# A change to a kernel

A Trainium2 kernel in raw Bass. Each change is traced through the code before it is run; then its result is given, and at the end why.

## The inputs

From the reference program:

~~~python
D_MODEL = 1024
BATCH = 1
SEQ = 512
DEPTH = 1
CHUNK = 64
D_MIX = D_MODEL
HEAD_DIM = 64
D_RWKV = D_MIX // 2
D_SB = D_MIX - D_RWKV
H_RWKV = D_RWKV // HEAD_DIM
H_SB = D_SB // HEAD_DIM
DECAY_LORA = 64
ICLR_LORA = 64
GATE_LORA = 128
VRES_LORA = 32
C_RWKV = 3 * D_RWKV + DECAY_LORA + ICLR_LORA + GATE_LORA
C_IN = C_RWKV + 3 * D_SB
SB_BLOCK = 128
N_EXPERTS = 32
TOP_K = 4
D_FF_EXPERT = D_MODEL
SWIGLU_ALPHA = 1.702
SWIGLU_LIMIT = 7.0
MOE_BLOCK = 128
NORM_EPS = 1e-6
GN_EPS = 1e-5 * HEAD_DIM
L2_EPS = 1e-12
CONV_WIDTH_A = D_MODEL // 2
CONV_K = 3
N_HEADS = 8
N_KV_GROUPS = 2
HEADS_PER_GROUP = N_HEADS // N_KV_GROUPS
ATTN_WIDTH = N_HEADS * HEAD_DIM
KV_WIDTH = N_KV_GROUPS * HEAD_DIM
CMP_BLOCK = 32
CMP_STRIDE = 16
SEL_BLOCK = 64
N_SEL = 16
WINDOW = 512
Q_BLOCK = 128
N_NSA_BRANCH = 3
ROPE_THETA = 10000.0
D_FF = 2816
N_MERGE = 2
EPS = 1e-6
NEG = -1e30
FORCE = 1e9
IN_COLS = sum(SPLIT_SIZES)
_drawn_inputs = setup_inputs
def setup_inputs(seed=0):
    out = dict(first_inputs(seed))
    for name, value in second_inputs(seed + 1).items():
        if name != "x":
            out[name + "_2"] = value
    return out
def setup_inputs(seed=0):
    import zlib
    import numpy as np
    out = dict(_drawn_inputs(seed))
    spreads = {}
    factors = {'norm1_g': 4.444,
     'decay_up': 2.854,
     'iclr_a0': 3.349,
     'k_k': 15.176,
     'lnx_w': 29.619,
     'lnx_b': 28.436,
     'q_norm_g': 6.024,
     'k_norm_g': 8.0,
     'sb_out_g': 18.217,
     'router_b': 15.018,
     'exp_b1': 8.0,
     'exp_b2': 25.41,
     'norm1_g_2': 3.165,
     'q_norm_g_2': 34.812,
     'k_norm_g_2': 34.208,
     'cmp_k_pe_2': 23.743,
     'cmp_v_pe_2': 33.072,
     'norm2_g_2': 15.36,
     'ffn_conv_b_2': 22.551,
     'norm2_g': 4.672}
    for name, (base, spread) in spreads.items():
        noise = np.random.default_rng([zlib.crc32(name.encode()), seed]).standard_normal(out[name].shape)
        drawn = base * np.exp(spread * noise) if base else spread * noise
        out[name] = jnp.asarray(drawn.astype(out[name].dtype))
    for name, factor in factors.items():
        out[name] = (out[name] * factor).astype(out[name].dtype)
    return out
~~~

## The kernel

This version passes the check below. Parts that the changes do not touch are left out, as marked.

~~~python
from contextlib import ExitStack
import numpy as np
import concourse.bass as bass
from concourse import mybir
ALU = mybir.AluOpType
ACT = mybir.ActivationFunctionType
AX = mybir.AxisListType
F32 = mybir.dt.float32
I32 = mybir.dt.int32
U32 = mybir.dt.uint32
BF16 = mybir.dt.bfloat16
P = 128
T = 512
D = 1024
KD = D // P
NT = T // P
# ... lines 17 to 19 left out
TOP_K = 4
# ... lines 21 to 37 left out
SLOTS = 6
QT4 = 4
SG = 32
GROUPS = 3
CAP = GROUPS * SG
MAX_PASS = -(-T // CAP)
# ... lines 44 to 126 left out
WIN = dict(lora=(1536, [12, 13]), k=(512, [4, 5, 6, 7]), r=(0, [0, 1, 2, 3]), q=(1792, [14, 15, 16, 17]), sk=(2304, [18, 19, 20, 21]),
# ... lines 128 to 153 left out
    before = [[("gu", KF - 5, 3)] * 2, [("gu", KF - 3, 3)] * 2, [("fd", 0, 7), ("fd", 0, 3)], [("fd", 1, 7), ("fd", 1, 3)]]
# ... lines 155 to 170 left out
HALF = T // 2
# ... lines 172 to 177 left out
def program(nc, a, out):
# ... lines 179 to 223 left out
    with ExitStack() as ctx:
        def sb(name, shape, dt=F32):
            return ctx.enter_context(nc.sbuf_tensor(name, shape, dt))
        def sem(name):
            return ctx.enter_context(nc.semaphore(name))
        ring = sb("ring", [P, SLOTS * MAX_CHUNK])
        xT = sb("xT", [P, KD, T])
        hT = sb("hT", [P, KD, T])
# ... lines 232 to 235 left out
        attn = sb("attn", [P, 320])
        mod = sb("mod", [P, 48])
        gain = sb("gain", [P, KD])
        small = sb("small", [P, 132])
        psum = ctx.enter_context(nc.psum_tensor("psum", [P, 8 * T], F32))
        bank = [psum[:, i * T:(i + 1) * T] for i in range(8)]
# ... lines 242 to 246 left out
        def A(i, n=1):
            return arena[:, i * T:(i + n) * T]
        def R(i, n=1):
            return ring[:, i * T:(i + n) * T]
        ident = const("ident")
        ones = const("ones")
# ... lines 253 to 282 left out
        h2_out, rows_in, y_out, idx_used, y_free = (sem(n) for n in ("h2_out", "rows_in", "y_out", "idx_used", "y_free"))
        b1_in, w1_free, w2_free = (sem(n) for n in ("b1_in", "w1_free", "w2_free"))
        oh_ready, idx_mm, idx_f, idx_sb, gx_sb, glu_ready, lin_ready, sig_ready, act_ready = (sem(n) for n in (
            "oh_ready", "idx_mm", "idx_f", "idx_sb", "gx_sb", "glu_ready", "lin_ready", "sig_ready", "act_ready"))
        aT_sb, ye_sb = (sem(n) for n in ("aT_sb", "ye_sb"))
        rows_ready, mix_mm, sum_ready, choice_chain, passed = (sem(n) for n in (
# ... lines 289 to 295 stand in the diff
        x2_ready, sums_ready = sem("x2_ready"), sem("sums_ready")
# ... lines 297 to 303 stand in the diff
        cmp_mm, hid_sb, gate_chain = (sem(n) for n in ("cmp_mm", "hid_sb", "gate_chain"))
        gate_done = sem("gate_done")
        mg_ready, conv_ready, silu_ready, out_sent = (sem(n) for n in ("mg_ready", "conv_ready", "silu_ready", "out_sent"))
        zs = lambda m, n=1: A(m, n)
        q_sb, k_sb = A(14, 4).rearrange("p (c t) -> p c t", c=4), A(18, 4).rearrange("p (c t) -> p c t", c=4)
# ... lines 309 to 326 left out
        start_decay = attn[:, 128:144].rearrange("p (c k) -> p c k", c=4)
        hflat = hT[:, :, :].rearrange("p k t -> p (k t)")
# ... lines 329 to 335 left out
        LOW = [packed(hflat[:, g * T:(g + 1) * T]) for g in range(NT)]
        L21 = [packed(hflat[:, (4 + g) * T:(5 + g) * T]) for g in range(NT)]
# ... lines 338 to 341 left out
        am_first = hflat[:, 0:6 * T].rearrange("p (h n) -> p h n", h=NH)
        am_second = [x.rearrange("p (h n) -> p h n", h=4) for x in (A(28, 3), A(0, 3))]
        AM = lambda k, h: am_first[:, h, :] if k % 2 == 0 else am_second[h // 4][:, h % 4, :]
        W_sb = hflat[:, 6 * T:7 * T]
        U_sb = hflat[:, 7 * T:8 * T]
# ... lines 347 to 350 left out
        yvar, ystd, ovar, ostd = (attn[:, 32 * i:32 * i + 32] for i in range(4))
# ... lines 352 to 364 left out
        XR = A(0, 2)[:, 0:GROUPS * 256].rearrange("p (g n) -> p g n", g=GROUPS)
# ... lines 366 to 368 left out
        wide = lambda i: A(i, 2)[:, 0:GROUPS * 256].rearrange("p (s n) -> p s n", s=GROUPS)
# ... lines 370 to 372 left out
        aT2 = A(10, 2)[:, 0:GROUPS * 256]
        aT2k = aT2.rearrange("p (s t c i) -> p s t c i", s=GROUPS, t=QT4, c=2)
# ... lines 375 to 377 left out
        OH_ID = A(22)[:, 256:320].bitcast(BF16)[:, 0:NT * 2 * GROUPS].rearrange("p (t g i) -> p t g i", t=NT, g=GROUPS)
        SLOT_GROUP = A(23)[:, 0:136].rearrange("p (t e) -> p t e", t=NT)
        SLOT_IN = A(23)[:, 136:272].rearrange("p (t e) -> p t e", t=NT)
        hid_psum = lambda first: psum[:, first * T:(first + GROUPS) * T].rearrange("p (s i n) -> p s i n", s=GROUPS, i=2)
# ... lines 382 to 384 left out
        GATE_T = A(26)
        LAST_SRC = [A(i).rearrange("p (t n) -> p t n", t=NT) for i in (24, 25, 27)]
        LAST_GATE = small[:, 96:96 + NT * GROUPS].rearrange("p (t s) -> p t s", t=NT)
        LAST_AT = [A(14), A(15), hflat[:, 5 * T:6 * T]]
        logits_T = A(27)[:, 0:P]
# ... lines 390 to 399 stand in the diff
        SEL = route[:, 128:256].rearrange("p (t e) -> p t e", t=NT)
        GATE = route[:, 256:384].rearrange("p (t e) -> p t e", t=NT)
        GTMP = route[:, 384:416]
        POS = route[:, 416:416 + 4 * 34].rearrange("p (t e) -> p t e", t=NT)
        TOPV = route[:, 552:584].rearrange("p (t e) -> p t e", t=NT)
# ... lines 405 to 414 left out
        slot_token = small[:, 8:8 + GROUPS].bitcast(U32)
        slot_f = small[:, 0:GROUPS]
        choice_at = small[:, 48:64]
        choice_in = small[:, 64:80]
        choice_gate = small[:, 80:96]
# ... lines 420 to 444 left out
        first_sum = lambda m: A(28)[:, m % 2 * HALF:(m % 2 + 1) * HALF]
        second_sum = lambda m: A(29)[:, m % 2 * HALF:(m % 2 + 1) * HALF]
        third_sum = lambda m: A(30)[:, m % 2 * HALF:(m % 2 + 1) * HALF]
        late_up = lambda m: A(31)[:, m % 2 * HALF:(m % 2 + 1) * HALF]
        h_sum = lambda i: R(32 + 2 * i, 2).rearrange("p (k t) -> p k t", k=4)
        h_part = lambda k, t: hT[:, 4 * k:4 * k + 4, t * HALF:(t + 1) * HALF]
        w_sum = lambda m, i: R(40 + 4 * (m % 2) + i).rearrange("p (k n) -> p k n", k=4)
        nsa_gate = attn[:, 0:96].rearrange("p (t g) -> p t g", t=NT)
# ... lines 453 to 471 left out
        place2, total = {}, [16 * sum(v == s for v in slot_of.values()) for s in range(SLOTS)]
        last_in = {}
        before = {}
# ... lines 475 to 532 left out
        def sb_part(first, kt):
            x, lo = ((0, 0), (1, 0), (2, 0), (1, 384))[kt]
# ... lines 535 to 569 left out
        def _(sp):
            sp.dma_start(vec[:, :], a["vecs"]).then_inc(tables_in, 16)
            sp.dma_start(u_pos[:, :], a["positions"]).then_inc(tables_in, 16)
            sp.dma_start(xT[:, :, :], a["xT"]).then_inc(x_in, 16)
# ... lines 574 to 576 left out
            for (kind, i), s, after in loads:
# ... lines 578 to 587 left out
                lo = 512 * i if kind == "ada" else WIN[i][0]
# ... lines 589 to 627 left out
            sp.wait_ge(rows_in, 16 * GROUPS)
            load_w2(0, 0)
            sp.wait_ge(lin_ready, 1)
            for q in range(QT4):
                sp.dma_start(B2[q * EXPERTS:(q + 1) * EXPERTS, :], a["exp_b2"][0][:, q * 256:(q + 1) * 256]).then_inc(moe_in, 16)
            sp.wait_ge(npass_ready, 1)
            passes = sp.value_load(n_pass[0:1, 0:1], min_val=1, max_val=MAX_PASS)
# ... lines 635 to 646 left out
            for r in range(TOP_K):
                sp.wait_ge(yr_last[r], passes * 16)
# ... lines 649 to 683 left out
            for q in range(KD // 2):
                tile_evacuated(sp, ("fd", q, 4))
                tile_evacuated(sp, ("fd", q, 5))
                sp.dma_start(o[:, 2 * q + 1, :], xT[:, 2 * q + 1, :]).then_inc(out_sent, 16)
                tile_evacuated(sp, ("fd", q, 3))
                tile_evacuated(sp, ("fd", q, 2))
                sp.dma_start(o[:, 2 * q, :], xT[:, 2 * q, :]).then_inc(out_sent, 16)
            sp.wait_ge(out_sent, 16 * KD)
        @block.gpsimd
        def _(pool):
# ... lines 694 to 696 left out
            for r in range(TOP_K):
# ... lines 698 to 705 left out
            passes = pool.value_load(n_pass[0:1, 0:1], min_val=1, max_val=MAX_PASS)
            pool.wait_ge(h2_out, 16 * NT)
            def gather(j, n):
# ... lines 709 to 711 left out
                for g in range(GROUPS):
# ... lines 713 to 715 left out
            def gathered(j, n):
                pool.wait_ge(rows_in, (j * TURNS + n) * (16 * GROUPS) + 16 * GROUPS)
                pool.sem_inc(idx_used, 1)
            def store(j, e):
                pool.wait_ge(ye_sb, j * EXPERTS + (e + 2))
                pool.sem_inc(pool_turn, 1)
                for q in range(QT4):
                    dst = y_rows[bass.ds(e, 1)][:, :, :, q * 256:(q + 1) * 256].rearrange("a s i n -> i (a s) n")
                    pool.dma_start(dst, Y[q * SG:(q + 1) * SG]).then_inc(y_out, 16)
# ... lines 725 to 727 left out
            y_rows = y_d.rearrange("(e s i) n -> e s i n", s=GROUPS, i=SG)
            with pool.Fori(0, passes) as j:
# ... lines 730 to 737 left out
                pool.wait_ge(rows_ready, j + 1)
                store(j, EXPERTS - 2)
                pool.wait_ge(aT_sb, j * EXPERTS + (EXPERTS + 1))
                stored(j, EXPERTS - 2)
                pool.sem_inc(idx_used, 1)
                pool.sem_inc(pool_turn, 1)
                for i in range(NT * TOP_K):
                    if i == 11:
# ... lines 746 to 752 stand in the diff
                        .then_inc(landed, 16)
                pool.wait_ge(passed, j + 1)
            pool.wait_ge(x2_ready, 1)
            for j, name in enumerate(("cmp_k_w1_2", "cmp_v_w1_2")):
                src = a[name][0].rearrange("(i d) n -> d i n", d=HD)
                for g in range(2):
                    pool.dma_start(cmp_w1[j][g * HD:(g + 1) * HD, :, :], src).then_inc(cw_in, 16)
            for j, name in enumerate(("cmp_k_w2_2", "cmp_v_w2_2")):
                pool.dma_start(cmp_w2[j * HD:(j + 1) * HD, :], a[name][0]).then_inc(cw_in, 16)
        @block.scalar
        def _(act):
# ... lines 764 to 772 left out
            def square(k):
                act.activation(hT[:, k, :], xT[:, k, :], ACT.Square).then_inc(sq_ready, 1)
            def root(stage):
                if stage != 2:
                    act.wait_ge(ss_done, SS_AT[stage])
                act.activation(root_q, bank[SS_BANK[stage]][:, 0:P], ACT.Sqrt, scale=1.0 / D, bias=eps(0)).then_inc(rs_ready, 1)
            def scale_shift(stage, shift):
                for k in range(KD):
                    act.wait_ge(scaled_ready, stage * (KD + 1) + k + 2)
                    act.activation(hT[:, k, :], hT[:, k, :], ACT.Identity, scale=gain[:, k:k + 1], bias=mod[:, shift + k:shift + k + 1])\
# ... lines 783 to 791 left out
            def take_mod(i):
                act.wait_ge(mod_part, i + 1)
                if i >= 2:
                    act.wait_ge(mod_mm, i - 1)
                act.activation(acc[i % 2], bank[MOD_BANK[i]][:, :], ACT.Copy).then_inc(ada_used, 1)
            def first_affine(ks, at):
                act.wait_ge(scaled_ready, at)
                for k in ks:
                    act.activation(hT[:, k, :], hT[:, k, :], ACT.Identity, scale=gain[:, k:k + 1], bias=mod[:, k:k + 1]).then_inc(h_ready, 1)
# ... lines 801 to 806 left out
            def scaled(m):
                act.wait_ge(filled, plan.at["z", m] + 1)
                act.activation(zs(m), bank[plan.bank(("z", m))][:, :], ACT.Copy, scale=omu[:, m:m + 1]).then_inc(z_scaled, 1)
# ... lines 810 to 813 left out
            def head_square(i):
                take(("z", NZ + i), A(NZ + i), ACT.Copy)
                tile_evacuated(act, ("z", NZ + i))
                act.activation(qk_sq(i), A(NZ + i), ACT.Square).then_inc(qk2_ready, 1)
# ... lines 818 to 833 left out
            for c in range(4):
                act.wait_ge(kk0_ready, c + 1)
                act.activation(nrm[:, c, :], kkT[:, c, :], ACT.Square).then_inc(kk2_ready, 1)
# ... lines 837 to 839 left out
            for c in range(4):
                if c == 2:
                    scaled(2)
                for k in range(NT):
                    act.activation(E2[:, c, k, :], E1[:, c, k, :], ACT.Exp, scale=DECAY_K, bias=nmids[:, c, k:k + 1])
                    act.activation(E1[:, c, k, :], E1[:, c, k, :], ACT.Exp, scale=-DECAY_K, bias=mids[:, c, k:k + 1]).then_inc(exp_ready, 1)
            act.activation(start_decay, mids, ACT.Exp)
            act.activation(small[:, 32:48], small[:, 0:16], ACT.Exp, scale=-1.0).then_inc(exp_ready, 1)
# ... lines 848 to 858 left out
            act.activation(qkr, bank[b][0:16, :], ACT.Sqrt, scale=eps(2)[0:16], bias=eps(3)[0:16]).then_inc(evac[b], 1)
# ... lines 860 to 881 left out
            for lv in range(6):
                for g in range(NT):
                    act.wait_ge(xn_mm, 2 * (lv * NT + g) + 2)
                    act.activation(X[g], packed(bank[2 * g + 1][:, :]), ACT.Copy).then_inc(x_sb, 1)
            for g in range(NT):
                act.wait_ge(inv_mm, 2 * NT + g + 1)
                act.activation(L21[g][HD:P, :, :], packed(bank[2 * g + 1][HD:P, :]), ACT.Copy).then_inc(inv_sb, 1)
            for g in range(NT):
                act.wait_ge(inv_mm, 3 * NT + g + 1)
                act.activation(XTF[g][0:HD, :, HD:P], packed(bank[2 * g][0:HD, :]), ACT.Copy, scale=-1.0).then_inc(inv_sb, 1)
# ... lines 892 to 909 left out
            def take_y(t):
                act.wait_ge(filled, plan.at["yT", t] + 1)
                src = bank[plan.bank(("yT", t))]
                for c in range(4):
                    ins = act.activation(mixT(c)[:, t * P:(t + 1) * P], src[:, c * P:(c + 1) * P], ACT.Identity,
                                         scale=col("lnx_w", c), bias=col("lnx_b", c))
# ... lines 916 to 918 left out
            for h in range(NH):
                if h == NH - 2:
                    act.wait_ge(var_ready, NT)
                    act.activation(ystd, yvar, ACT.Sqrt, scale=1.0 / HD, bias=eps(1)).then_inc(std_ready, 1)
# ... lines 923 to 933 left out
            act.activation(ostd, ovar, ACT.Sqrt, scale=1.0 / HD, bias=eps(0)).then_inc(std_ready, 1)
            for t in range(NT):
                act.wait_ge(filled, plan.at["oT", t] + 1)
                src = bank[plan.bank(("oT", t))]
                for c in range(4):
                    ins = act.activation(mixT(4 + c)[:, t * P:(t + 1) * P], src[:, c * P:(c + 1) * P], ACT.Copy,
                                         scale=col("sb_out_g", c))
# ... lines 941 to 948 left out
            for t in range(NT):
                for i in range(2):
                    take(("ht", t, i), h2_split[:, t, 4 * i:4 * i + 4], ACT.Copy,
# ... lines 952 to 954 left out
            act.activation(GATE_T, bank[b][:, :], ACT.Copy).then_inc(evac[b], 1)
            act.wait_ge(npass_ready, 1)
            passes = act.value_load(n_pass[0:1, 0:1], min_val=1, max_val=MAX_PASS)
            def load_b1(e):
                rows = a["exp_b1"][0][bass.ds(e, 1), :].rearrange("o (m q x) -> o q m x", q=QT4, x=64)
                for q in range(QT4):
                    act.dma_start(B1_ROWS[q * SG:q * SG + 1].rearrange("p (m x) -> p m x", x=64), rows[:, q]).then_inc(b1_in, 16)
            def expert(j, e):
                it = j * EXPERTS + e
                act.wait_ge(glu_ready, it + 1)
                act.activation(SGM, G, ACT.Sigmoid, scale=1.702).then_inc(sig_ready, 1)
            with act.Fori(0, passes) as j:
# ... lines 967 to 971 left out
                expert(j, EXPERTS - 1)
                act.wait_ge(w2_free, (j * EXPERTS + EXPERTS - 1) * (QT4 * KD) + 2 * QT4 * KD)
                act.wait_ge(y_free, (j * EXPERTS + EXPERTS - 1) + 1)
                act.activation(Y, psum[:, 3 * T:3 * T + GROUPS * 256].rearrange("p (s n) -> p s n", s=GROUPS), ACT.Copy).then_inc(ye_sb, 1)
                for s in range(GROUPS):
# ... lines 977 to 986 stand in the diff
                    f, lo = {1: (0, 0), 6: (0, HALF), 7: (1, HALF), 4: (1, 0)}[n]
                    key = ("qk", g, n)
                    take(key, qk_tile(g, f)[:, lo:lo + HALF], ACT.Copy, bank[plan.bank(key)][:, 0:HALF])
            act.wait_ge(stats_ready, 1)
            act.activation(nmax[:, 0:48], nmax[:, 0:48], ACT.Sqrt, scale=1.0 / HD, bias=eps(0)).then_inc(stats_rt, 1)
# ... lines 992 to 995 left out
            for c in range(2):
                take(("ac", c), yaT[:, c, :], ACT.Copy)
# ... lines 998 to 1000 left out
            def gate_step(g, n):
                key = ("mh", g, n)
                half = bank[plan.bank(key)][:, 0:HALF]
                low, high = slice(0, HALF), slice(HALF, T)
                if n in (1, 6):
                    take(key, gate_tile(g, 0)[:, low if n == 1 else high], ACT.Copy, half)
                elif n == 7:
                    take(key, gate_tile(g, 1)[:, high], ACT.Copy, half)
                elif n == 4:
                    take(key, gate_tile(g, 1)[:, low], ACT.Sigmoid, half)
# ... lines 1011 to 1016 left out
            def take_turned(j):
                for t in (2 * j, 2 * j + 1):
                    b = plan.bank(("qkT", t))
                    act.wait_ge(filled, plan.at["qkT", t] + 1)
                    act.activation(QT[:, :, t * P:(t + 1) * P], bank[b][:, :].rearrange("p (c q) -> p c q", c=4), ACT.Copy).then_inc(evac[b], 1)
                for t in (2 * j, 2 * j + 1):
                    b = plan.bank(("kkT", t))
                    act.wait_ge(filled, plan.at["kkT", t] + 1)
                    act.activation(A(14, 2).rearrange("p (b n) -> p b n", b=2)[:, :, t * P:(t + 1) * P],
                                   bank[b][:, 0:256].rearrange("p (b n) -> p b n", b=2), ACT.Copy).then_inc(evac[b], 1)
            for i, (g, n) in enumerate(GATE_PRODUCTS):
                if i == 7:
                    act.wait_ge(stats_ready, 2)
                    act.activation(cstat[0:N_CMP, 0:2], cstat[0:N_CMP, 0:2], ACT.Sqrt, scale=1.0 / HD, bias=eps(0)[0:N_CMP]).then_inc(stats_rt, 1)
                elif i == 14:
                    b = plan.bank(("kcT",))
                    act.wait_ge(filled, plan.at["kcT",] + 1)
                    act.activation(KcT, bank[b][:, 0:N_CMP], ACT.Copy).then_inc(evac[b], 1)
# ... lines 1035 to 1049 left out
            def take_compressed(t):
                act.wait_ge(co_mm, 2 * t + 2)
                act.activation(ybT[:, :, t * P:(t + 1) * P], bank[4 + t % 2][:, :].rearrange("p (c q) -> p c q", c=4), ACT.Copy).then_inc(co_sb, 1)
# ... lines 1053 to 1061 left out
            def turned(p):
                n = (p // 8 + 1) * P
                for g in range(2):
# ... lines 1065 to 1067 left out
                    act.activation(PTb[g][:, 0:n], bank[4 + g][:, 0:n], ACT.Copy).then_inc(pt_sb, 1)
# ... lines 1069 to 1123 left out
        def _(dve):
# ... lines 1125 to 1154 left out
            def add_product(m, n, dst, kept):
# ... lines 1156 to 1159 left out
                dve.tensor_tensor(dst, kept[0], bank[b][:, 0:HALF], ALU.add).then_inc(evac[b], 1)
# ... lines 1161 to 1166 left out
            def gated(m):
# ... lines 1168 to 1172 left out
                if m == KF - 1:
                    tile_evacuated(dve, key)
                    dve.tensor_tensor(actT(m)[:, 0:HALF], A(26 + m % 2)[:, 0:HALF], first_sum(m), ALU.mult).then_inc(h_ready, 1)
                else:
                    dve.wait_ge(filled, plan.at[key] + 1)
                    dve.tensor_tensor(actT(m)[:, 0:HALF], A(26 + m % 2)[:, 0:HALF], bank[b][:, 0:HALF], ALU.mult).then_inc(evac[b], 1)
# ... lines 1179 to 1234 left out
            def add_out(g, n):
# ... lines 1236 to 1242 left out
                dve.tensor_tensor(x, x, bank[b][:, 0:HALF], ALU.add).then_inc(evac[b], 1)
            def add_gate(g, n):
                f, lo, kept = {2: (0, 0, 1), 5: (1, HALF, 7), 3: (0, HALF, 6)}[n]
# ... lines 1246 to 1249 left out
                dve.tensor_tensor(x, x, bank[plan.bank(key)][:, 0:HALF], ALU.add).then_inc(evac[plan.bank(key)], 1)
# ... lines 1251 to 1268 left out
            def scale_tiles(stage):
                dve.wait_ge(ss_done, SPREAD_AT[stage])
                for k in range(KD):
                    dve.tensor_tensor(hT[:, k, :], xT[:, k, :], bank[SPREAD_BANK][:, :], ALU.mult).then_inc(scaled_ready, 1)
# ... lines 1273 to 1315 left out
            def first_gain(lo):
                dve.wait_ge(mod_mm, 2 if lo == 0 else 4)
# ... lines 1318 to 1556 left out
            for m in range(KD):
                b = plan.bank(("wo", m))
                dve.wait_ge(filled, plan.at["wo", m] + 1)
                dve.scalar_tensor_tensor(out=xT[:, m, :], in0=bank[b][:, :], scalar=mod[:, 16 + m:17 + m], in1=xT[:, m, :],
                                         op0=ALU.mult, op1=ALU.add).then_inc(evac[b], 1)
            dve.scalar_tensor_tensor(out=gain[:, :], in0=mod[:, 32:40], scalar=1.0, in1=vec[:, VEC_AT["norm2_g"]:VEC_AT["norm2_g"] + KD],
# ... lines 1563 to 1573 left out
            dve.tensor_tensor(TOPG, TOPV[:, :, 0:TOP_K], TOPV[:, :, 0:1].to_broadcast([P, NT, TOP_K]), ALU.subtract).then_inc(top_ready, 1)
# ... lines 1575 to 1579 left out
            for r in range(TOP_K):
# ... lines 1581 to 1590 left out
            link_to(dve.tensor_tensor(TOPG, TOPG, GSUM[:, :, None].to_broadcast([P, NT, TOP_K]), ALU.mult), route_ready)
# ... lines 1592 to 1601 left out
            link(dve.tensor_scalar(POS[:, :, 0:EXPERTS], POS[:, :, 0:EXPERTS], -1.0, None, ALU.add))
            dve.sem_inc(lin_ready, 1)
            dve.sem_inc(ye_sb, 1)
            dve.sem_inc(aT_sb, 1)
            dve.sem_inc(gx_sb, 1)
# ... lines 1607 to 1613 stand in the diff
                dve.stream_shuffle(B1_ALL, B1_ROWS, [0] * SG).then_inc(moe_chain, 1)
            def mark_slots(j, n):
                dve.wait_ge(idx_mm, j * LOOKS + n + 1)
                for t in range(NT):
                    dve.tensor_scalar(OH[:, t, :].rearrange("p (q s) -> p q s", q=QT4), const("iota", SG)[:, None, :].to_broadcast([P, QT4, SG]), SLOT_IN[:, t, bass.ds(n, 1)], None, ALU.is_equal)
                    ins = dve.scalar_tensor_tensor(out=OH_ID[:, t, :, :], in0=const("iota", GROUPS)[:, :, None].to_broadcast([P, GROUPS, 2]),
                                                   scalar=SLOT_GROUP[:, t, bass.ds(n, 1)], op0=ALU.is_equal, op1=ALU.mult,
                                                   in1=token[:, t, None, :].to_broadcast([P, GROUPS, 2]))
                ins.then_inc(oh_ready, 1)
            def split_slots(j):
                dve.tensor_scalar(SLOT_GROUP, POS, float(SG), None, ALU.is_ge).then_inc(choice_chain, 1)
                dve.wait_ge(choice_chain, j * CHOICE_LINKS + 1)
                dve.scalar_tensor_tensor(out=SLOT_GROUP, in0=POS, scalar=2.0 * SG, in1=SLOT_GROUP, op0=ALU.is_ge, op1=ALU.add).then_inc(choice_chain, 1)
                dve.wait_ge(choice_chain, j * CHOICE_LINKS + 2)
                dve.scalar_tensor_tensor(out=SLOT_IN, in0=SLOT_GROUP, scalar=-float(SG), in1=POS, op0=ALU.mult, op1=ALU.add).then_inc(choice_chain, 1)
                dve.wait_ge(choice_chain, j * CHOICE_LINKS + 3)
            def turn_rows(j, n):
                dve.wait_ge(rows_in, (j * TURNS + n) * (16 * GROUPS) + 16 * GROUPS)
                dve.wait_ge(w1_free, (j * EXPERTS + n) * (QT4 * KD) + QT4 * KD)
                dve.transpose(XG.rearrange("p k (g s) -> p g k s", g=GROUPS), XR.rearrange("p g (k r) -> p g k r", k=KD)).then_inc(gx_sb, 1)
            def look_up(j, n):
                i = j * LOOKS + n
                dve.wait_ge(idx_mm, i + 2)
                dve.tensor_reduce(slot_f, bank[7][:, 0:2 * GROUPS].rearrange("p (g i) -> p g i", g=GROUPS), AX.X, ALU.add).then_inc(idx_f, 1)
# ... lines 1638 to 1640 left out
            def activations(j, e, first=0):
# ... lines 1642 to 1645 left out
                half = lambda i: (hid_psum(first)[:, :, i, :], B1[:, None, i, :].to_broadcast([P, GROUPS, 256]))
                dve.tensor_tensor(G, *half(0), ALU.add).then_inc(moe_chain, 1)
                dve.wait_ge(moe_chain, it * LINKS + 2)
                dve.tensor_scalar(G, G, 7.0, None, ALU.min).then_inc(glu_ready, 1)
                dve.tensor_tensor(LIN, *half(1), ALU.add).then_inc(lin_ready, 1)
# ... lines 1651 to 1657 left out
            def turn_activations(j, e):
# ... lines 1659 to 1661 left out
                dve.transpose(aT2.rearrange("p (m c i) -> p m c i", c=2, i=SG), GT).then_inc(aT_sb, 1)
            def take_rows(j, e):
# ... lines 1664 to 1666 left out
                dve.tensor_copy(Y, psum[:, 3 * T:3 * T + GROUPS * 256].rearrange("p (s n) -> p s n", s=GROUPS)).then_inc(ye_sb, 1)
            by_tile = lambda x: x.rearrange("p (t r) -> p t r", t=NT)
            with dve.Fori(0, passes) as j:
# ... lines 1670 to 1681 left out
                for t in range(NT):
                    for r in range(TOP_K):
                        ins = dve.scalar_tensor_tensor(out=picks[:, t * TOP_K + r, :], in0=const("expert"), scalar=TOPF[:, t, r:r + 1],
                                                       in1=POS[:, t, 0:EXPERTS], op0=ALU.is_equal, op1=ALU.mult)
                ins.then_inc(choice_chain, 1)
                dve.wait_ge(choice_chain, j * CHOICE_LINKS + 4)
                dve.tensor_reduce(choice_at, picks, AX.X, ALU.add).then_inc(choice_chain, 1)
                dve.wait_ge(choice_chain, j * CHOICE_LINKS + 5)
                dve.tensor_scalar(by_tile(GTMP[:, 16:32]), TOPF[:, :, 0:TOP_K], EXPERTS - 2.0, float(CAP), ALU.min, ALU.mult)
                dve.tensor_scalar(choice_in, choice_at, 0.0, float(CAP - 1), ALU.max, ALU.min).then_inc(choice_chain, 1)
                dve.wait_ge(choice_chain, j * CHOICE_LINKS + 6)
                dve.tensor_tensor(GTMP[:, 0:NT * TOP_K], GTMP[:, 16:32], choice_in, ALU.add)
                dve.tensor_tensor(choice_gate, choice_in, choice_at, ALU.is_equal).then_inc(choice_chain, 1)
                dve.wait_ge(choice_chain, j * CHOICE_LINKS + 7)
                dve.tensor_copy(choice_row, GTMP[:, 0:NT * TOP_K])
                dve.scalar_tensor_tensor(out=by_tile(choice_gate), in0=TOPF[:, :, 0:TOP_K], scalar=EXPERTS - 1.5, in1=by_tile(choice_gate),
                                         op0=ALU.is_lt, op1=ALU.mult).then_inc(choice_chain, 1)
                dve.wait_ge(choice_chain, j * CHOICE_LINKS + 8)
                dve.tensor_tensor(by_tile(choice_gate), by_tile(choice_gate), TOPG, ALU.mult).then_inc(choice_chain, 1)
                dve.wait_ge(choice_chain, j * CHOICE_LINKS + 9)
                dve.sem_inc(rows_ready, 1)
# ... lines 1703 to 1712 left out
                for t in range(NT):
                    ins = dve.scalar_tensor_tensor(out=LAST_GATE[:, t, :], in0=const("iota", GROUPS), scalar=SLOT_GROUP[:, t, EXPERTS - 1:EXPERTS],
                                                   in1=GATE[:, t, EXPERTS - 1:EXPERTS].to_broadcast([P, GROUPS]), op0=ALU.is_equal, op1=ALU.mult)
                ins.then_inc(choice_chain, 1)
                dve.wait_ge(choice_chain, j * CHOICE_LINKS + 10)
                for s in range(GROUPS):
                    for t in range(NT):
                        ins = dve.tensor_scalar(LAST_SRC[s][:, t, :].rearrange("p (q i) -> p q i", q=QT4),
# ... lines 1721 to 1745 stand in the diff
            dve.sem_inc(x2_ready, 1)
            def sum_qk_w(c):
                g = 2 * c
                loaded2(dve, ("q2", "kv2")[c])
                dve.tensor_tensor(qk_sum(g, 0), qk_w(g, 0, 1), qk_w(g, 0, 0), ALU.subtract).then_inc(sums_ready, 1)
# ... lines 1751 to 1765 left out
            def add_qk(g, n):
                f, lo, kept = {2: (0, 0, 1), 5: (1, HALF, 7), 3: (0, HALF, 6)}[n]
# ... lines 1768 to 1770 left out
                x = qk_tile(g, f)[:, lo:lo + HALF]
                dve.tensor_tensor(x, x, bank[plan.bank(key)][:, 0:HALF], ALU.add).then_inc(evac[plan.bank(key)], 1)
# ... lines 1773 to 1787 left out
            for i, (g, n) in enumerate(GATE_PRODUCTS):
# ... lines 1789 to 1898 left out
            def scale_weights(p):
                t, c, j = pair(p)
                n = (t + 1) * P
                for g in range(2):
                    u, v = unit(p, g), 2 * p + g
                    gate = 3 * (c + 4 * g) + 1 + j
# ... lines 1905 to 2057 left out
            def add_down(q, n):
# ... lines 2059 to 2065 left out
                dve.tensor_tensor(x, x, bank[b][:, 0:HALF], ALU.add).then_inc(evac[b], 1)
# ... lines 2067 to 2092 left out
        def _(pe):
# ... lines 2094 to 2110 left out
            def sum_quarters(stage, k, squares):
                for q in range(NT):
                    ins = mm(bank[SS_BANK[stage]][q * SG:(q + 1) * SG, 0:P], ones[:, 0:SG], squares[:, k, q * P:(q + 1) * P],
                             start=(k == 0), stop=(k == KD - 1), skip_group_check=True)
                return ins
# ... lines 2116 to 2131 left out
            def mod_products(i):
# ... lines 2133 to 2140 left out
                ins.then_inc(mod_part, 1)
# ... lines 2142 to 2399 left out
            def logits(h, new, again):
# ... lines 2401 to 2410 left out
                for kt in (0, 1, 3, 2):
                    if new:
                        ins = mm(sb_logits(kt), k_sb[hp, c, kt * P:(kt + 1) * P], q_sb[hp, c, kt * P:T], start=(kt != 3), stop=True,
                                 skip_group_check=True)
                        if kt == 2:
                            ins.then_inc(l_mm, 1)
                    if again:
                        mm(sb_sums(kt), k_sb[gp, d, kt * P:(kt + 1) * P], q_sb[gp, d, kt * P:T], start=(kt != 3), stop=True,
                           skip_group_check=True)
# ... lines 2420 to 2519 left out
            passes = pe.value_load(n_pass[0:1, 0:1], min_val=1, max_val=MAX_PASS)
# ... lines 2521 to 2535 left out
            def hidden(j, e, freed, first=0):
# ... lines 2537 to 2539 left out
                for k in range(KD):
                    pe.wait_ge(w1_in[k], it * 16 + 16)
                    w = w1_slot(k).rearrange("p (m q x) -> p q m x", q=QT4, x=64)
                    for s in range(GROUPS):
                        for q in range(QT4):
                            ins = mm(bank[first + s][q * SG:(q + 1) * SG, :], XG[:, k, s * SG:(s + 1) * SG], w[:, q],
                                     start=(k == 0), stop=(k == KD - 1))
                            if s == GROUPS - 1:
                                ins.then_inc(w1_free, 1)
            def rows(j, e):
# ... lines 2550 to 2552 left out
                for k in range(KD):
                    if k % 2 == 0:
                        pe.wait_ge(w2_in[k // 2], it * 16 + 16)
                    for s in range(GROUPS):
                        for q in range(QT4):
                            ins = mm(bank[3 + s // 2][q * SG:(q + 1) * SG, (s % 2) * 256:(s % 2 + 1) * 256], aT2k[:, s, k // 2, k % 2, :],
                                     w2_slot(k)[:, q * 256:(q + 1) * 256], start=(k == 0 and s != 1), stop=(k == KD - 1),
                                     skip_group_check=True)
                            if s == GROUPS - 1:
                                ins.then_inc(w2_free, 1)
            with pe.Fori(0, passes) as j:
# ... lines 2564 to 2584 left out
                for s in range(GROUPS):
                    for t in range(NT):
                        ins = pe.transpose(bank[5 + s][:, t * P:(t + 1) * P], LAST_SRC[s][:, t, :], ident)
                    ins.then_inc(mix_mm, 1)
                pe.wait_ge(ye_sb, j * EXPERTS + (EXPERTS + 1))
                pe.wait_ge(last_sb, j * GROUPS + GROUPS)
                for half in range(2):
                    for q in range(QT4):
                        qp = slice(q * SG, (q + 1) * SG)
                        mm(bank[2 * q + half][:, :], B2[qp, half * P:(half + 1) * P], GATE_T[qp, :], start=True, stop=True, skip_group_check=True)
                for s in range(GROUPS):
                    for half in range(2):
                        for q in range(QT4):
                            qp = slice(q * SG, (q + 1) * SG)
                            ins = mm(bank[2 * q + half][:, :], Y[qp, s, half * P:(half + 1) * P], LAST_AT[s][qp, :], start=False, stop=True,
# ... lines 2600 to 2615 stand in the diff
            def qk_product(g, n):
                key = ("qk", g, n)
                b = plan.bank(key)
                pe.wait_ge(evac[b], plan.turn(key))
                left, right, h_sums, w_sums = {
# ... lines 2621 to 2631 left out
                for k in range(4):
                    if (g, n) == (0, 1):
                        pe.wait_ge(h_ready, 2 * KD + k + 1)
                    ins = mm(bank[b][:, 0:HALF], left[:, k, :], right[:, k, :], start=(k == 0 and n in (1, 2, 5)), stop=(k == 3),
                             skip_group_check=True)
# ... lines 2637 to 2641 left out
            fill(("kc",), [(w[:, k, 0:P], hT[:, k, :]) for k in range(KD)])
            fill(("vc",), [(w[:, k, P:2 * P], hT[:, k, :]) for k in range(KD)])
            for t in range(NT):
                fill(("g2", t), [(hT[:, k, t * P:(t + 1) * P], w[:, k, 256:280]) for k in range(KD)], cols=24)
            def project(key):
# ... lines 2647 to 2650 left out
                fill(key, [(w[:, k, c * P:(c + 1) * P], hT[:, k, :]) for k in range(KD)])
            def gate_product(g, n):
# ... lines 2653 to 2663 left out
                for k in range(4):
                    ins = mm(bank[b][:, 0:HALF], left[:, k, :], right[:, k, :], start=(k == 0 and n in (1, 2, 5)), stop=(k == 3),
                             skip_group_check=True)
# ... lines 2667 to 2696 left out
            pe.transpose(bank[b][:, 0:N_CMP], kcn, ident[0:N_CMP, 0:N_CMP]).then_inc(filled, 1)
# ... lines 2698 to 2833 left out
            def out_product(g, n):
# ... lines 2835 to 2851 left out
                for k in range(4):
                    ins = mm(bank[b][:, 0:HALF], left[:, k, :], right[:, k, :], start=(k == 0 and n in (1, 2, 5)), stop=(k == 3),
                             skip_group_check=True)
# ... lines 2855 to 2863 left out
            def half_product(m, n):
# ... lines 2865 to 2881 left out
                for k in range(4):
                    ins = mm(bank[b][:, 0:HALF], left[:, k, :], right[:, k, :], start=(k == 0 and n in (1, 2, 5)), stop=(k == 3),
                             skip_group_check=True)
# ... lines 2885 to 2913 left out
def kernel(**inputs):
# ... lines 2915 to 2931 left out
    arrays = dict(vecs=vecs, consts=constants(),
                  xT=np.ascontiguousarray(i["x"][0].T.reshape(KD, P, T).transpose(1, 0, 2)))
# ... lines 2934 to 2945 left out
~~~

## The check

Each version is built for the chip and then run in the instruction-level simulator with its race detector on. The run must end, and the outputs must be finite and agree with the reference within bounds. A version can fail by a data race, a semaphore race, a deadlock, NaN or inf, wrong values, a read of memory that it has not written, or a refusal by the build. The simulator fills memory that was never written with NaN and refuses most reads of bytes that still belong to an earlier tile.

## Change 1, to the kernel above

~~~diff
--- before.py
+++ after.py
@@ -289,7 +289,6 @@
             "rows_ready", "mix_mm", "sum_ready", "choice_chain", "passed"))
         yr_in = [sem(f"yr_in{t}") for t in range(NT - 1)]
         yr_last = [sem(f"yr_last{r}") for r in range(TOP_K)]
-        square2 = A(0, KD).rearrange("p (k t) -> p k t", k=KD)
         SS_BANK = (4, 0, 0, 4)
         moe_chain, pool_turn = sem("moe_chain"), sem("pool_turn")
         cw_in = sem("cw_in")
@@ -297,7 +296,7 @@
         scaled_ready = sem("scaled_ready")
         x2_tile, sq2_ready = sem("x2_tile"), sem("sq2_ready")
         stats_ready, stats_rt, q_ready, k_ready, kc_ready = (sem(n) for n in ("stats_ready", "stats_rt", "q_ready", "k_ready", "kc_ready"))
-        mod_part = sem("mod_part")
+        mod_part, part_ready = sem("mod_part"), sem("part_ready")
         cs_ready, cp_exp, cp_ready, co_mm, co_sb = (sem(n) for n in ("cs_ready", "cp_exp", "cp_ready", "co_mm", "co_sb"))
         s2_mm, mx_ready, p_ready, pg_ready, pt_mm, pt_sb, o2_mm, yb_ready = (sem(n) for n in (
             "s2_mm", "mx_ready", "p_ready", "pg_ready", "pt_mm", "pt_sb", "o2_mm", "yb_ready"))
@@ -390,10 +389,10 @@
         B1_ROWS = hflat[:, 0:T]
         B1_ALL = hflat[:, T:2 * T]
         B1 = B1_ALL.rearrange("p (i n) -> p i n", i=2)
-        B2 = hflat[:, 4 * T:4 * T + 256]
+        B2 = attn[:, 0:256]
         YR = [A(16, 2), A(18, 2), A(20, 2), A(30, 2), hflat[:, 2 * T:4 * T], hflat[:, 6 * T:8 * T]]
-        YR += [A(i, 2) for i in (0, 2, 4, 6, 8, 22, 24, 10)] + [A(18, 2), A(20, 2)]
-        MIXED = GROUPS + NT + KD
+        YR += [A(i, 2) for i in (0, 2, 4, 6, 8, 22, 24, 10)] + [A(16, 2), A(20, 2)]
+        MIXED = GROUPS + 2 * KD + 1
         router_w = A(31)[:, 0:KD * EXPERTS].rearrange("p (k n) -> p k n", k=KD)
         route = A(28, 2)
         LG = route[:, 0:128].rearrange("p (t e) -> p t e", t=NT)
@@ -746,7 +745,7 @@
                         pool.wait_ge(mix_mm, j * MIXED + GROUPS)
                         pool.sem_inc(pool_turn, 1)
                     if i == 14:
-                        pool.wait_ge(sum_ready, j * NT + 1)
+                        pool.wait_ge(sum_ready, j * (2 * NT) + 2)
                         pool.sem_inc(pool_turn, 1)
                     landed = yr_last[i % TOP_K] if i // TOP_K == NT - 1 else yr_in[i // TOP_K]
                     pool.indirect_dma_start(YR[i], None, y_d, bass.IndirectOffsetOnAxis(ap=choice_row[:, i:i + 1], axis=0))\
@@ -977,10 +976,26 @@
                     act.wait_ge(mix_mm, j * MIXED + (s + 1))
                     act.activation(LAST_AT[s], bank[5 + s][:, :], ACT.Copy).then_inc(last_sb, 1)
                 act.preload_act_table_set("sqrt_and_others")
-                for k in range(KD):
-                    act.wait_ge(x2_tile, j * KD + (k + 1))
-                    act.activation(square2[:, k, :], xT[:, k, :], ACT.Square).then_inc(sq2_ready, 1)
-            act.wait_ge(mix_mm, passes * MIXED)
+                def first_parts(t):
+                    for r in (0, 2):
+                        if t < NT - 1:
+                            act.wait_ge(yr_in[t], j * (16 * TOP_K) + 16 * TOP_K)
+                        else:
+                            act.wait_ge(yr_last[r], j * 16 + 16)
+                        part = YR[t * TOP_K + r]
+                        act.activation(part, part, ACT.Copy, scale=choice_gate[:, t * TOP_K + r:t * TOP_K + r + 1]).then_inc(part_ready, 1)
+                def squares(half):
+                    lo = half * HALF
+                    for k in range(KD):
+                        act.wait_ge(x2_tile, j * (2 * KD) + (half * KD + k + 1))
+                        act.activation(hT[:, k, lo:lo + HALF], xT[:, k, lo:lo + HALF], ACT.Square).then_inc(sq2_ready, 1)
+                act.wait_ge(rows_ready, j + 1)
+                for t in range(NT):
+                    first_parts(t)
+                    if t == 2:
+                        squares(0)
+                squares(1)
+                act.wait_ge(mix_mm, j * MIXED + MIXED)
             root(2)
             for g, n in GATE_PRODUCTS:
                 if n in (1, 4, 6, 7):
@@ -1607,7 +1622,7 @@
             dve.wait_ge(npass_ready, 1)
             passes = dve.value_load(n_pass[0:1, 0:1], min_val=1, max_val=MAX_PASS)
             LINKS = 4
-            CHOICE_LINKS = 10 + NT * (TOP_K - 1)
+            CHOICE_LINKS = 10
             def bias_arrived(j, e):
                 dve.wait_ge(b1_in, (j * EXPERTS + e) * (16 * QT4) + 16 * QT4)
             def spread_bias():
@@ -1721,25 +1736,28 @@
                                                 const("iota", SG)[:, None, :].to_broadcast([P, QT4, SG]),
                                                 SLOT_IN[:, t, EXPERTS - 1:EXPERTS], LAST_GATE[:, t, s:s + 1], ALU.is_equal, ALU.mult)
                 ins.then_inc(oh_ready, 1)
-                for t in range(NT):
-                    if t < NT - 1:
-                        dve.wait_ge(yr_in[t], j * (16 * TOP_K) + 16 * TOP_K)
-                    total = YR[t * TOP_K]
-                    for r in range(TOP_K):
-                        if t == NT - 1:
+                def add_parts(t):
+                    for i, r in enumerate((1, 3)):
+                        if t < NT - 1:
+                            dve.wait_ge(yr_in[t], j * (16 * TOP_K) + 16 * TOP_K)
+                        else:
                             dve.wait_ge(yr_last[r], j * 16 + 16)
-                        gate = choice_gate[:, t * TOP_K + r:t * TOP_K + r + 1]
-                        if r == 0:
-                            ins = dve.tensor_scalar(total, total, gate, None, ALU.mult)
-                        else:
-                            dve.wait_ge(choice_chain, j * CHOICE_LINKS + (10 + t * (TOP_K - 1) + r))
-                            ins = dve.scalar_tensor_tensor(out=total, in0=YR[t * TOP_K + r], scalar=gate, in1=total,
-                                                           op0=ALU.mult, op1=ALU.add)
-                        ins.then_inc(choice_chain if r < TOP_K - 1 else sum_ready, 1)
-                for m in range(KD):
-                    dve.wait_ge(mix_mm, j * MIXED + (GROUPS + NT + m))
-                    dve.scalar_tensor_tensor(out=xT[:, m, :], in0=bank[m][:, :], scalar=mod[:, 40 + m:41 + m], in1=xT[:, m, :],
-                                             op0=ALU.mult, op1=ALU.add).then_inc(x2_tile, 1)
+                        dve.wait_ge(part_ready, j * (2 * NT) + (2 * t + i + 1))
+                        n = t * TOP_K + r
+                        dve.scalar_tensor_tensor(out=YR[n], in0=YR[n], scalar=choice_gate[:, n:n + 1], in1=YR[n - 1],
+                                                 op0=ALU.mult, op1=ALU.add).then_inc(sum_ready, 1)
+                def mix_half(half):
+                    lo = half * HALF
+                    for m in range(KD):
+                        dve.wait_ge(mix_mm, j * MIXED + (GROUPS + half * KD + m + 1))
+                        dve.scalar_tensor_tensor(out=xT[:, m, lo:lo + HALF], in0=bank[m][:, lo:lo + HALF], scalar=mod[:, 40 + m:41 + m],
+                                                 in1=xT[:, m, lo:lo + HALF], op0=ALU.mult, op1=ALU.add).then_inc(x2_tile, 1)
+                add_parts(0)
+                add_parts(1)
+                mix_half(0)
+                add_parts(2)
+                add_parts(3)
+                mix_half(1)
                 dve.memset(GATE_T, 0.0)
                 dve.tensor_scalar(POS, POS, -float(CAP), None, ALU.add).then_inc(passed, 1)
                 dve.wait_ge(passed, j + 1)
@@ -2600,16 +2618,23 @@
                                      skip_group_check=True)
                 ins.then_inc(y_free, 1)
                 for t in range(NT):
-                    pe.wait_ge(sum_ready, j * NT + (t + 1))
-                    total = YR[t * TOP_K]
-                    for m in range(KD):
-                        ins = mm(bank[m][:, t * P:(t + 1) * P], total[:, m * P:(m + 1) * P], ident, start=False, stop=True,
-                                 skip_group_check=True)
-                        if m == KD - 1 or t == NT - 1:
-                            ins.then_inc(mix_mm, 1)
-                for k in range(KD):
-                    pe.wait_ge(sq2_ready, j * KD + (k + 1))
-                    ins = sum_quarters(2, k, square2)
+                    if t == 2:
+                        pe.wait_ge(x2_tile, j * (2 * KD) + KD)
+                    for i, r in enumerate((1, 3)):
+                        pe.wait_ge(sum_ready, j * (2 * NT) + (2 * t + i + 1))
+                        part = YR[t * TOP_K + r]
+                        for m in range(KD):
+                            ins = mm(bank[m][:, t * P:(t + 1) * P], part[:, m * P:(m + 1) * P], ident, start=False, stop=True,
+                                     skip_group_check=True)
+                            if t % 2 == 1 and r == 3:
+                                ins.then_inc(mix_mm, 1)
+                pe.wait_ge(x2_tile, j * (2 * KD) + KD + 1)
+                for half in range(2):
+                    for k in range(KD):
+                        pe.wait_ge(sq2_ready, j * (2 * KD) + (half * KD + k + 1))
+                        for q in (2 * half, 2 * half + 1):
+                            ins = mm(bank[SS_BANK[2]][q * SG:(q + 1) * SG, 0:P], ones[:, 0:SG], hT[:, k, q * P:(q + 1) * P],
+                                     start=(k == 0), stop=(k == KD - 1), skip_group_check=True)
                 ins.then_inc(mix_mm, 1)
             pe.wait_ge(x2_ready, 1)
             spread(2)
~~~

### Trace

1. The diff, hunk by hunk.
   - `square2` (A(0..7)) goes.
   - Semaphore `part_ready` is added.
   - `B2` moves from hflat[4T:4T+256] to `attn[:, 0:256]`. `YR[14]` moves from A(18,2) to A(16,2). `MIXED` becomes GROUPS + 2·KD + 1.
   - Pool's wait at i == 14 becomes `sum_ready` ≥ 8j+2.
   - ScalarE now scales parts r = 0 and 2 in place, writes squares into `hT` by halves, and waits `mix_mm` each pass.
   - `CHOICE_LINKS` becomes 10.
   - VectorE adds pairs and updates `xT` by halves.
   - TensorE transposes two parts per t, waits on `x2_tile`, and sums the squares from `hT` into bank 0.

2. Does `MIXED` match the increments? Per pass `mix_mm` gets GROUPS = 3 from the LAST_SRC transposes. It gets 8 more at t=1, r=3 and 8 at t=3, r=3, through `if t % 2 == 1 and r == 3`. One more follows the square sums. The total is 20 = 3+16+1. `mix_half(0)` waits 4..11 and `mix_half(1)` waits 12..19; for j=1 these are 24..31 and 32..39. ScalarE waits 20, then 40. The counts agree.

3. Does `CHOICE_LINKS = 10` match? `split_slots` gives 3 and `picks` 1. `choice_at`, `choice_in`, the `is_equal`, the `is_lt` and the TOPG multiply bring it to 9. LAST_GATE makes 10. The twelve increments of the old accumulation chain are deleted with their waits, so the next pass starts at 10j as its waits expect.

4. The other counters per pass. `part_ready` rises twice for each t, 8 in all, and VectorE waits 8j+2t+i+1, giving 1..8. `sum_ready` also rises 8, and TensorE waits on the same numbers. `x2_tile` and `sq2_ready` rise 16; the waits run 1..16 in pass 0 and 17..32 in pass 1. All are consistent.

5. Is the sum of the four choices right? For t=0, ScalarE makes g0·YR[0] and g2·YR[2]. VectorE makes YR[1] = g1·YR[1] + YR[0] and YR[3] = g3·YR[3] + YR[2]. TensorE adds YR[1] and YR[3] into every bank m. For t=3 the pairs are (12,13) and (14,15). Each gate is applied once, and each row enters once.

6. Are those reads ordered after the gathers? For t<3 both engines wait for 64 on `yr_in[t]`. For t=3 ScalarE waits `yr_last[0]` and `yr_last[2]`, VectorE waits `yr_last[1]` and `yr_last[3]`, and `part_ready` carries the first pair across. The Trainium skill's DMA page says the full count means all data landed, and these are full counts. `choice_gate` is ready behind `act.wait_ge(rows_ready, j + 1)`. VectorE cannot rewrite it next pass before the eighth `part_ready`.

7. Does the new alias of `YR[14]` hold? Gather 14 lands in A(16,2), which is YR[0], and gather 15 in A(20,2), which is YR[2]. These are the two buffers TensorE does not read at t=0. Their last reader is VectorE's add, and `sum_ready` = 2 follows the r=3 add that reads YR[2]. YR[1] (A18) and YR[3] (A30), which TensorE may still be reading, receive nothing. The earlier choice A(18,2) would be unsafe now, and the diff replaces it.

8. Can TensorE and VectorE meet in one PSUM bank? In `mix_half(0)`, VectorE reads bank m after TensorE's last t=1 matmul in it, while TensorE goes on to later banks. Before t=2 TensorE waits `x2_tile` ≥ 16j+8, so all first-half reads are over. At t=3 increment 12+m follows the last write of bank m. The square sums enter bank 0 after `x2_tile` ≥ 16j+9, the ninth being VectorE's second-half read of bank 0. Closed for all eight banks.

9. Do the accumulate bits survive the split? The bias matmuls use `start=True` over all 512 columns of every bank, and later writes use `start=False`. VectorE's reads leave the bits alone. The square sums use `start` once per q, each q in its own 32-partition quadrant of bank 0, so q=2 and 3 in half 1 do not disturb q=0 and 1. No group is broken.

10. What do the squares overwrite in `hT`? Slice 0 is B1_ROWS, 1 is B1_ALL, 2-3 YR[4], 4 the old B2, 5 LAST_AT[2], 6-7 YR[5]. Square k=0 waits `x2_tile` 16j+1, which follows `mix_mm` 20j+4, the t=1, r=3, m=0 matmul. TensorE matmuls complete in program order, so all reads of LAST_AT[2] and YR[5] are done; YR[4] was read by VectorE's earlier add. B1 was consumed before the last expert's activations. B2 would still be read in a second pass, and its move keeps it alive.

11. Next pass: can a bias load hit B1_ROWS while TensorE reads the squares? The loads go from ScalarE's queue, and `act.wait_ge(mix_mm, j * MIXED + MIXED)` now sits inside the pass, so loads issued later follow those reads. Lines 967 to 971, which place the loads, are left out. VectorE's shuffle into B1_ALL follows `b1_in`. Pool's gathers into YR[4] and YR[5] follow `aT_sb` and `rows_ready` of that pass, behind the experts' matmuls.

12. Is `attn[:, 0:256]` free? The printed users are `yvar`..`ostd`, `start_decay`, and later `nsa_gate`. The first ones end before routing, and SP loads B2 after `lin_ready` ≥ 1, raised by VectorE after routing. `nsa_gate` belongs to the second layer, after the mix. Lines 405 to 414, where TOPF and TOPG are placed, are left out, so a printed conflict cannot be shown. The 256 columns fit within 320, and partitions are unchanged.

13. Deadlock? ScalarE runs parts 0, 1, 2, then squares(0), which needs `mix_half(0)`. That needs only parts 0 and 1. Part 3 follows, then `mix_half(1)` and squares(1). Pool's gather 14 needs only t=0. TensorE's wait before t=2 needs `mix_half(0)`, and its wait for the ninth `x2_tile` follows increment 12. No cycle forms.

14. After the loop, `root(2)` reads bank 0 behind the last pass's `mix_mm`. `norm_plain` overwrites `hT` after `ss_done`, downstream of that root. `x2_ready` follows `mix_half(1)`, after every read of YR[13] and YR[15].

15. Weighing: no printed line gives a fault. The riskiest new access is the squares written into `hT` over YR[4], YR[5], LAST_AT[2] and the bias rows, closed by the `x2_tile` wait and the per-pass `mix_mm` wait. The remaining doubt is an unseen alias in `attn` or hflat. The forecast is a pass.

Verdict before the run: it passes the check (chance of passing: 82 in 100).

### Result

The version passed the check. It also gave the right result on a Trainium2 chip.

## Why change 1 passed

A near version failed with a data race:

~~~text
PsumBankConflict: PSUM bank conflict (core 0): DVE READ(psum) and the earlier PE WRITE(psum) both use PSUM bank 0, partitions 0-31, and nothing orders them: the earlier instruction is PE instruction #8373 and engine DVE is only synchronized with PE instructions through #8363.
Prior Instruction I-9018 :  PE Matmult wait:S[sq2_ready]>=R[PE_tmp_9015] out=[dt.float32@psum_set:[[4096, 32], [1, 128]]] in=[dt.float32@hT_set+512:[[4096, 128], [1, 128]], dt.float32@cst_set+128:[[2318, 128], [1, 32]]] start_tensor_calc=False stop_tensor_calc=False tile_size=(128, 32) tile_position=(0, 0) 
[cut]
~~~

From that version to this one:

~~~diff
--- before.py
+++ after.py
@@ -2619,4 +2619,6 @@
                 ins.then_inc(y_free, 1)
                 for t in range(NT):
+                    if t == 2:
+                        pe.wait_ge(x2_tile, j * (2 * KD) + KD)
                     for i, r in enumerate((1, 3)):
                         pe.wait_ge(sum_ready, j * (2 * NT) + (2 * t + i + 1))
@@ -2627,4 +2629,5 @@
                             if t % 2 == 1 and r == 3:
                                 ins.then_inc(mix_mm, 1)
+                pe.wait_ge(x2_tile, j * (2 * KD) + KD + 1)
                 for half in range(2):
                     for k in range(KD):
~~~

The weakest place is bank 0 after the last transposes. `SS_BANK = (4, 0, 0, 4)` puts the square sums there, while `mix_half(1)` still has to read `bank[0]` from column 256 on. `sq2_ready` does not order the two: half 0 of the squares needs only `x2_tile` 16j+1 to 16j+8, all from `mix_half(0)`. The line that does is `pe.wait_ge(x2_tile, j * (2 * KD) + KD + 1)`; the ninth increment comes from VectorE's second-half read of bank 0.

The near version lacks that line. Its message names a PE matmul waiting on `sq2_ready`, reading `hT_set+512` (k=1, q=0) and writing bank 0, partitions 0-31, against a DVE READ ordered with PE only through #8363. That read is likely `mix_half(1)` at m=0, whose `mix_mm` wait covers only the transposes.

The two touch different columns, 0-127 and 256-511. The rule is the Trainium skill's PSUM page: two engines may not use one bank × 32-partition quadrant at once, whatever the columns. The message applies it. The page says a collision on the chip raises an error and mostly spoils the read; for the near version on a chip this is not run.

The trace in hindsight. Step 8 decided it: it placed the square sums after `x2_tile` ≥ 16j+9 and named the ninth increment as VectorE's second-half read of bank 0. Step 15 ranked the squares written into `hT` as riskiest, while the near version failed in the bank of step 8.

Step 10 is false where it says "B1 was consumed before the last expert's activations": `half` inside `activations` reads `B1`, so those activations consume it. The squares still come later.

Step 11 (load placement) and step 12 (aliases in `attn`) rested on left-out lines; the simulator and chip passes show no harm there in the runs made. How many passes those runs took is not printed.

To carry over. When a reduction reuses a PSUM bank that another engine now drains in halves, check that the first matmul into it waits for the last half's read of that bank, not just for its own operands, even where the columns differ.
